# A change to a kernel

A Trainium2 kernel in Tile. Each change is traced through the code before it is run; then its result is given, and at the end why.

## The inputs

From the reference program:

~~~python
D_MODEL = 1024
BATCH = 1
SEQ = 1024
DEPTH = 2
N_MIXERS = 4
ALPHA = (2 * DEPTH) ** 0.25
BETA = (8 * DEPTH) ** -0.25
LN_EPS = 1e-5
ML_HEADS = 4
ML_DV = D_MODEL // ML_HEADS
ML_DK = ML_DV // 2
ML_CHUNK = 64
ML_IN = 2 * ML_HEADS * ML_DK + 2 * D_MODEL + 4 * ML_HEADS
GLA_HEADS = 4
GLA_DK = D_MODEL // 2 // GLA_HEADS
GLA_DV = D_MODEL // GLA_HEADS
GLA_RANK = 16
GLA_TAU = 16.0
GLA_CHUNK = 32
GLA_IN = 2 * GLA_HEADS * GLA_DK + 2 * D_MODEL + 2 * GLA_RANK
LRU_WIDTH = D_MODEL
LRU_BLOCKS = 4
LRU_BW = LRU_WIDTH // LRU_BLOCKS
CONV_WIDTH = 4
LRU_C = 8.0
LRU_IN = 2 * LRU_WIDTH
MLA_HEADS = 8
MLA_NOPE = 128
MLA_ROPE = 64
MLA_DV = 128
MLA_Q_RANK = 384
MLA_KV_RANK = 256
MLA_IN = MLA_Q_RANK + MLA_KV_RANK + MLA_ROPE
ROPE_THETA = 10000.0
Q_BLOCK = 128
N_EXPERTS = 16
EXPERT_FF = 1024
CAPACITY_FACTOR = 2
N_MLSTM = (DEPTH - 0 + N_MIXERS - 1) // N_MIXERS
N_GLA = (DEPTH - 1 + N_MIXERS - 1) // N_MIXERS
N_LRU = (DEPTH - 2 + N_MIXERS - 1) // N_MIXERS
~~~

The reference program's inputs, by name, type and shape:

~~~text
x: float32 [1, 1024, 1024]
positions: int32 [1, 1024]
mlstm_w_in: float32 [1, 1024, 3088]
mlstm_gate_b: float32 [1, 2, 2, 4]
mlstm_norm_g: float32 [1, 1024]
mlstm_w_out: float32 [1, 1024, 1024]
gla_w_in: float32 [1, 1024, 3104]
gla_gate_w: float32 [1, 2, 16, 512]
gla_gate_b: float32 [1, 2, 512]
gla_norm_g: float32 [1, 1024]
gla_w_out: float32 [1, 1024, 1024]
lru_w_in: float32 [0, 1024, 2048]
lru_conv_w: float32 [0, 4, 1024]
lru_conv_b: float32 [0, 1024]
lru_gate_a_w: float32 [0, 2, 4, 256, 256]
lru_gate_a_b: float32 [0, 2, 1024]
lru_gate_x_w: float32 [0, 2, 4, 256, 256]
lru_gate_x_b: float32 [0, 2, 1024]
lru_lambda: float32 [0, 2, 1024]
lru_w_out: float32 [0, 1024, 1024]
mla_w_in: float32 [0, 1024, 704]
mla_q_norm_g: float32 [0, 384]
mla_kv_norm_g: float32 [0, 256]
mla_w_uq: float32 [0, 384, 1536]
mla_w_ukv: float32 [0, 256, 2048]
mla_w_out: float32 [0, 1024, 1024]
moe_router: float32 [2, 1024, 16]
moe_w_gate: float32 [2, 16, 1024, 1024]
moe_w_up: float32 [2, 16, 1024, 1024]
moe_w_down: float32 [2, 16, 1024, 1024]
ln_g: float32 [2, 2, 1024]
ln_b: float32 [2, 2, 1024]
~~~

## The kernel

This version passes the check below. Parts that the changes do not touch are left out, as marked.

~~~python
import math
from contextlib import ExitStack
import numpy as np
import concourse.bass as bass
import concourse.tile as tile
from concourse import mybir
F32 = mybir.dt.float32
F32R = mybir.dt.float32r
BF = mybir.dt.bfloat16
I32 = mybir.dt.int32
U16 = mybir.dt.uint16
AF = mybir.ActivationFunctionType
ALU = mybir.AluOpType
AX = mybir.AxisListType
PSUM = bass.MemoryType.PSUM
DRAM = bass.MemoryType.DRAM
D = 1024
S = 1024
P = 128
NB = S // P
KC = D // P
# ... lines 22 to 24 left out
DV = 256
E = 16
CAP = 128
# ... lines 28 to 30 left out
BIG = -1.0e30
class Trunk:
# ... lines 33 to 35 left out
    def split(self, hi, lo, src, eng=None):
        return [self.nc.scalar.activation(hi, src, AF.Copy).ins,
                (eng or self.nc.vector).tensor_sub(lo, src, hi.bitcast(F32)).ins]
    def mm(self, out, l, r, start, stop):
        return self.nc.tensor.matmul(out, l, r, start=start, stop=stop).ins
    def rsqrt(self, pool, out, var, n, eps=EPS):
# ... lines 42 to 44 left out
        nc.vector.tensor_scalar(y.bitcast(I32), t.bitcast(I32), 1, None, op0=ALU.logical_shift_right)
        nc.vector.tensor_scalar(y.bitcast(I32), y.bitcast(I32), -1.0, 1597463007.0, op0=ALU.mult, op1=ALU.add)
        nc.vector.tensor_scalar(v, var, eps, -0.5, op0=ALU.add, op1=ALU.mult)
        for k in range(3):
# ... lines 49 to 53 left out
            nc.vector.scalar_tensor_tensor(out if k == 2 else y, t, 1.5, y, op0=ALU.add, op1=ALU.mult)
    def rsqrt_log(self, pool, out, var, scale, eps):
        nc = self.nc
        v, t, y = (pool.tile([P, 1], F32, name=f"rl_{c}", bufs=2) for c in "vty")
        nc.scalar.activation(t, var, AF.Ln, bias=self.eps[eps], scale=scale)
        nc.scalar.activation(y, t, AF.Exp, scale=-0.5)
        def newton():
            nc.vector.tensor_scalar(v, var, -0.5 * scale, -0.5 * eps, op0=ALU.mult, op1=ALU.add)
            nc.vector.scalar_tensor_tensor(t, y, v, y, op0=ALU.mult, op1=ALU.mult)
            nc.vector.scalar_tensor_tensor(out, t, 1.5, y, op0=ALU.add, op1=ALU.mult)
        return newton
    def consts(self):
        nc = self.nc
        cp = tp = self.cp
        jp = self.yp.tile([P, P], I32, name="y", bufs=6)
# ... lines 69 to 80 stand in the diff
        self.tri = cp.tile([P, P], BF, name="tri")
        nc.vector.tensor_scalar(self.tri, jp, 0.0, None, op0=ALU.is_ge)
        self.fold = cp.tile([2 * E, E], F32, name="fold")
        nc.vector.tensor_add(self.fold, self.ident[0:2 * E, 0:E], self.ident[0:2 * E, E:2 * E])
        self.slots = cp.tile([P, P], BF, name="slots")
        nc.gpsimd.iota(self.slots, pattern=[[1, P]], base=0, channel_multiplier=0,
                       allow_small_or_imprecise_dtypes=True)
        pi = tp.tile([P, 1], I32, name="pi")
        nc.gpsimd.iota(pi, pattern=[[0, 1]], base=0, channel_multiplier=1)
        self.pcol = cp.tile([P, 1], F32, name="pcol")
        nc.vector.tensor_copy(self.pcol, pi)
        y = lambda dt=F32: self.yp.tile([P, P], dt, name="y", bufs=6)
        j16, jf, same, low = y(I32), y(), y(), y()
        nc.vector.tensor_scalar(j16, jp, 15, None, op0=ALU.bitwise_and)
        nc.vector.tensor_scalar(same, j16, 0.0, None, op0=ALU.is_equal)
        nc.gpsimd.iota(j16, pattern=[[1, P]], base=0, channel_multiplier=0)
        nc.vector.tensor_scalar(j16, j16, 4, None, op0=ALU.logical_shift_right)
        j0 = tp.tile([P, 1], F32, name="j0")
        nc.vector.tensor_scalar(j0, self.pcol, 15.5, None, op0=ALU.is_le)
        nc.vector.tensor_copy(jf, j16)
        self.M = cp.tile([P, P], BF, name="M")
        nc.vector.scalar_tensor_tensor(low, jf, j0, same, op0=ALU.mult, op1=ALU.mult)
        nc.vector.tensor_copy(self.M, low)
        self.eps = {}
        for i, v in enumerate((EPS, EPS2)):
            self.eps[v] = cp.tile([P, 1], F32, name=f"eps{i}")
            nc.vector.memset(self.eps[v], v)
        j8 = tp.tile([P, 1], F32, name="j8")
        nc.vector.tensor_scalar(j8, j0, -8.0, 8.0, op0=ALU.mult, op1=ALU.add)
# ... lines 110 to 121 stand in the diff
            kw["space"] = space
        if side is not None:
            kw["side"] = side
        if space != DRAM:
            kw["reuse_waits"] = "tile"
        return self.tc.tile_pool(**kw)
    def pt(self, shape=(P, 4, P)):
        return self.pst.tile(list(shape), F32, name="pt", bufs=2)
    def bank(self, n=512):
        if self.po is None:
            return self.psp.tile([P, n], F32, name="pp", bufs=self.pps)
        self.nbank += 1
        return self.po.tile([P, n], F32, name="pq" if self.nbank % 4 > 1 else "po", bufs=2)
    def panel(self, w, c0):
# ... lines 136 to 138 left out
        hi = self.wp.tile([P, KC, P], F32R, name="whi", bufs=3)
        lo = self.wp.tile([P, KC, P], F32R, name="wlo", bufs=3)
        self.split(hi, lo, raw)
        return hi, lo
    def gate_panel(self, w):
# ... lines 144 to 146 left out
        hi = self.wp.tile([P, KC, P], F32R, name="whi", bufs=3)
        lo = self.wp.tile([P, KC, P], F32R, name="wlo", bufs=3)
# ... lines 149 to 156 left out
    def product_T(self, pan, parts=((0, 512), (512, 1024))):
        hi, lo = pan
        ps = [self.bank(b - a) for a, b in parts]
        xh, xl = self.xh, self.xl
# ... lines 161 to 166 left out
    def panel_v(self, w, h, eng=None):
        parts = []
        c0 = 1024 + h * DV
        for u in range(2):
# ... lines 171 to 173 left out
            lo = self.wp.tile([P, 4, DV], F32R, name="wlo", bufs=3)
# ... lines 175 to 177 left out
    def proj_v(self, parts, tb, v):
        ps = self.psp.tile([P, DV], F32, name="pp", bufs=self.pps)
        t = slice(tb * P, (tb + 1) * P)
        for c in range(KC):
            hi, lo = parts[c // 4]
            xh, xl = self.xh[c][:, t], self.xl[c][:, t]
# ... lines 184 to 197 left out
        for tb in range(NB):
            self.proj_v(pv, tb, v)
        return v
    def chunk_parts(self, src, n, scale=None):
        nc = self.nc
        hi = self.mp.tile([P, P], F32R, name=n + "h", bufs=self.ahead + 1)
        lo = self.mp.tile([P, P], F32R, name=n + "l", bufs=self.ahead + 1)
# ... lines 205 to 221 left out
    def qk_head(self, w, h, pq=None):
# ... lines 223 to 233 left out
    def head_norm(self, h, hs, mv):
        nc = self.nc
        sp = self.mp
        rs = sp.tile([P, NB], F32, name="hn_rs", bufs=2)
        self.rsqrt(sp, rs, mv[:, :, 1], NB)
        for tb in range(NB):
            nc.vector.tensor_scalar(hs[:, tb, :], hs[:, tb, :], mv[:, tb, 0:1], rs[:, tb:tb + 1],
                                    op0=ALU.subtract, op1=ALU.mult)
        y = [self.yp.tile([P, S], F32, name="y", bufs=6) if h < 3 else
             self.yp.tile([P, S], F32, name=f"rb{b}", bufs=1) for b in range(2)]
# ... lines 244 to 270 left out
    def mlstm_rows(self, pan, gb):
        nc = self.nc
        mp = self.mp
        T = lambda: self.yp.tile([P, S], F32, name="y", bufs=6)
        bias = mp.tile([P, 1], F32, name="gbias")
        nc.sync.dma_start(bias, gb)
        G = T()
        self.proj_T(pan, lambda u, ps: nc.scalar.activation(G[:, u], ps, AF.Identity, bias=bias))
        mk = self.yp.tile([P, S], BF, name="y", bufs=6)[0:36]
# ... lines 280 to 282 left out
        F, B, M, W = T()[0:36], T()[0:36], T()[0:36], T()[0:36]
        I = G[0:36]
        nc.vector.tensor_copy(F, G[64:100])
        nc.vector.scalar_tensor_tensor(B, F, -1.0, F, op0=ALU.mult, op1=ALU.max)
        nc.scalar.activation(B, B, AF.Exp, scale=-1.0)
        nc.scalar.activation(B, B, AF.Ln, bias=1.0)
        nc.vector.scalar_tensor_tensor(F, F, 0.0, B, op0=ALU.min, op1=ALU.subtract)
        nc.vector.tensor_tensor_scan(B, mk, F, 0.0, op0=ALU.mult, op1=ALU.add)
        nc.vector.tensor_tensor_scan(B[32:36, ::-1], mk[32:36, ::-1], F[32:36, ::-1], 0.0,
                                     op0=ALU.mult, op1=ALU.add)
        nc.vector.tensor_tensor_scan(M, F, I, 0.0, op0=ALU.add, op1=ALU.max)
        nc.vector.tensor_tensor_scan(M[32:36, ::-1], F[32:36, ::-1], I[32:36, ::-1], 0.0,
                                     op0=ALU.add, op1=ALU.max)
        U, R = I, B
# ... lines 297 to 308 left out
        def store(i, x):
            for d in range(2):
                nc.sync.dma_start(self.rw[i, d * H:(d + 1) * H, :], x[32 * d:32 * d + H])
# ... lines 312 to 318 left out
        nc.scalar.activation(M, M, AF.Exp, scale=-1.0)
# ... lines 320 to 330 left out
        sp = self.mp
# ... lines 332 to 400 left out
    def gla_gates(self, w_glr, gw, gb):
# ... lines 402 to 409 left out
        def weights(j, eng):
            raw = self.mp.tile([P, 2, P], F32, name="gr")
            eng.dma_start(raw, gw.rearrange("p (d h n) -> p d h n", d=2, h=H)[:, :, j])
            W = self.mp.tile([P, 2, P], F32R, name="gw")
# ... lines 414 to 416 left out
        W = weights(0, nc.gpsimd)
        B = self.mp.tile([P, 2 * H], F32, name="gb")
# ... lines 419 to 433 left out
        for i in range(2 * H):
# ... lines 435 to 454 left out
            if i % 2 and i < 7:
                W = weights(i // 2 + 1, nc.sync)
# ... lines 457 to 468 left out
    def gla_fast(self, h, q, k):
        nc = self.nc
        sp = self.mp
        qd, kd, gd = [], [], []
        for d in range(2):
            g = d * H + h
            la = self.la.pop(g)
            B = sp.tile([P, S], F32, name=f"wb{d}", bufs=1)
# ... lines 477 to 502 left out
    def gla_general(self, h, q, k):
        nc = self.nc
        sp = self.mp
# ... lines 506 to 512 left out
        for d in range(2):
            Q = self.yp.tile([P, S], F32, name=f"rb{d}", bufs=1)
            K = sp.tile([P, S], F32, name=f"wb{d}", bufs=1)
            T = sp.tile([P, S], F32, name="gT", bufs=1)
# ... lines 517 to 520 left out
            for lev in range(7):
# ... lines 522 to 535 left out
                T = T2
# ... lines 537 to 540 left out
    def level_masks(self):
        nc = self.nc
        sp = self.mp
# ... lines 544 to 547 left out
        nc.gpsimd.iota(x, pattern=[[1, P]], base=0, channel_multiplier=0)
        nc.gpsimd.iota(y, pattern=[[0, P]], base=0, channel_multiplier=1)
# ... lines 550 to 555 left out
    def gla_mix(self, h, q, k, v):
        nc = self.nc
        sp = self.mp
# ... lines 559 to 577 left out
        def step(i, d, x):
# ... lines 579 to 581 left out
            if i < NB - 1:
# ... lines 583 to 585 left out
                ge = lambda c: gd[d][:, c:c + 1]
# ... lines 587 to 611 left out
    def mixer(self, l, general=False):
# ... lines 613 to 619 left out
        with self.pool("mp", side="right") as self.mp, ExitStack() as ps:
            def psums():
                self.pps = 4 if l else 3
                self.psp = ps.enter_context(self.pool("psp", PSUM))
                self.psn = ps.enter_context(self.pool("psn", PSUM))
            if l == 0 or general:
                psums()
            else:
# ... lines 628 to 641 stand in the diff
                next(rows, None)
                v = self.v_head(w, 0, l)
            else:
                if general:
                    self.level_masks()
                if not general:
# ... lines 648 to 650 left out
                src = self.reload_x2() if general else self.ln2(0, False)
                x = next(src)
                gates = self.gla_gates(a["w_glr"], a["gla_gw"], a["gla_gb"])
                next(gates)
                def project(tb):
                    if tb == NB - 1:
                        next(gates)
# ... lines 658 to 660 left out
                for tb in range(NB):
                    if tb:
                        x = next(src)
                    for f in range(2):
                        pt = self.pt()
# ... lines 666 to 668 left out
                        ins = self.split(self.xhT[:, f * 4:f * 4 + 4, t], self.xlT[:, f * 4:f * 4 + 4, t], pt)
# ... lines 670 to 680 left out
                with (ExitStack() if general else self.tc.issue_after(self.last_row)):
                    pq = self.panel(w, 0)
# ... lines 683 to 710 left out
    def wout_chunk(self, w, c, pool, raw):
        nc = self.nc
        nc.sync.dma_start(raw, w[c * P:(c + 1) * P, :])
        hi = pool.tile([P, D], F32R, name="woh", bufs=4)
        lo = pool.tile([P, D], F32R, name="wol", bufs=4)
        g = self.ng[:, c:c + 1]
        nc.scalar.activation(hi, raw, AF.Copy, scale=g)
        nc.vector.scalar_tensor_tensor(lo, raw, g, hi.bitcast(F32), op0=ALU.mult, op1=ALU.subtract)
# ... lines 719 to 724 left out
        room = bl.tile([P, D], F32, name="xr", bufs=4)
# ... lines 726 to 737 left out
        pr = po.tile([P, 2 * E], F32, name="pm", bufs=1)
# ... lines 739 to 742 left out
    def out_block(self, l, tb, wo, bl, po, prev):
        nc, a = self.nc, self.a
        t = slice(tb * P, (tb + 1) * P)
        s = bl.tile([P, D], F32, name="xr", bufs=4)
        nc.sync.dma_start(s, (self.x2 if l else a["x"])[t, :])
# ... lines 748 to 753 left out
        ps = [self.bank() for _ in range(2)]
        st = self.bs.tile([P, 2, 6], F32, name="ln_st", bufs=2)
        halves = [slice(f * 512, (f + 1) * 512) for f in range(2)]
        steps = self.out_rest(tb, s, st, bl, po)
        def product(c, fs):
            wh, wl = wo[c]
            for (x, r, k) in ((yh, wh, 0), (yh, wl, 1), (yl, wh, 2)):
                for f in fs:
                    self.mm(ps[f], x[:, c, :], r[:, halves[f]], c == 0 and k == 0, c == KC - 1 and k == 2)
# ... lines 763 to 773 stand in the diff
                nc.vector.bn_stats(st[:, f, :], s[:, halves[f]])
            next(steps)
        else:
            for c in range(KC):
# ... lines 778 to 783 stand in the diff
                product(c, (1,))
                if c == 5:
                    next(steps)
                    next(prev)
            for i in (512, 768):
                add(slice(i, i + 256), 1)
            nc.vector.bn_stats(st[:, 1, :], s[:, halves[1]])
        return steps
    def out_rest(self, tb, s, st, bl, po):
        nc = self.nc
        t = slice(tb * P, (tb + 1) * P)
        last = tb == NB - 1
        xt = [self.xe.tile([P, KC, P], F32R, name=n) for n in ("ehi", "elo")]
        pl = po.tile([2 * E, P], F32, name="pl", bufs=1)
        mv = self.bs.tile([P, 2], F32, name="ln_mv", bufs=2)
        rs = self.bs.tile([P, 1], F32, name="ln_rs", bufs=2)
        def turn(f, n=4):
            for j in range(f * 4, f * 4 + 4, n):
                pt = self.pt((P, n, P))
                for i in range(n):
                    nc.tensor.transpose(pt[:, i, :], s[:, (j + i) * P:(j + i + 1) * P], self.ident)
                ins = self.split(xt[0][:, j:j + n, :], xt[1][:, j:j + n, :], pt)
            return ins
        def logits(f):
            for k in range(2):
                for c in range(f * 4, f * 4 + 4):
                    self.mm(pl, self.wrs[:, c, :], xt[k][:, c, :], c + k == 0, c + k == KC)
        if last:
            turn(0)
            yield
            logits(0)
            hi = turn(1, 2)
            nc.vector.bn_aggr(mv, st)
# ... lines 817 to 822 stand in the diff
            self.rsqrt(self.bs, rs, mv[:, 1:2], 1)
            yield
            turn(0)
            turn(1)
            yield
            logits(0)
            logits(1)
        ls = self.bs.tile([2 * E, P], F32, name="ls", bufs=2)
        nc.scalar.activation(ls, pl, AF.Copy)
        pm = po.tile([P, E], F32, name="pm", bufs=1)
        nc.tensor.matmul(pm, ls, self.fold, start=True, stop=True)
        lg = self.rq.tile([P, E], F32, name="lg", bufs=2)
        nc.vector.scalar_tensor_tensor(lg, self.rc[:, 0:E], mv[:, 0:1], pm, op0=ALU.mult, op1=ALU.subtract)
        nc.vector.scalar_tensor_tensor(lg, lg, rs, self.rc[:, E:], op0=ALU.mult, op1=ALU.subtract, reverse1=True)
        m = self.bs.tile([P, 1], F32, name="sm_m", bufs=2)
        nc.vector.tensor_reduce(m, lg, axis=AX.X, op=ALU.max, negate=True)
        z = self.bs.tile([P, 1], F32, name="sm_z", bufs=2)
        self.exp = nc.scalar.activation(lg, lg, AF.Exp, bias=m, accum_out=z).ins
        nc.vector.reciprocal(z, z)
        rep = self.rq.tile([P, 8, E], F32, name="rep", bufs=1)
        nc.vector.tensor_scalar(rep, lg[:, None, :].to_broadcast([P, 8, E]), z, None, op0=ALU.mult)
        aff = self.aff[:, tb, :]
        def rows():
# ... lines 846 to 851 stand in the diff
            low = lambda: nc.vector.tensor_scalar(self.al[:, t], w[:, 0::2], 32767, None, op0=ALU.bitwise_and)
            if last:
                self.fill.append(low)
            else:
                low()
# ... lines 857 to 866 stand in the diff
                nc.vector.tensor_sub(tmp, tmp, aux[:, :, k])
            nc.vector.tensor_copy(aux[:, :, 4], tmp)
        def row(k, u):
            y = s[:, u]
            if k == 0:
                nc.vector.scalar_tensor_tensor(y, y, mv[:, 0:1], self.g1t[:, u], op0=ALU.subtract, op1=ALU.mult)
            else:
                nc.vector.scalar_tensor_tensor(y, y, rs, self.b1t[:, u], op0=ALU.mult, op1=ALU.add)
        def store(eng):
            self.stored = eng.dma_start(self.x1[t, :], s).ins
            if not last:
                eng.dma_start(self.acc[t, :], s)
        if last:
            self.fill += [gates] + [lambda k=k, i=i: row(k, slice(i, i + 256)) for k in range(2) for i in range(0, D, 256)]
            self.store = store
        else:
            gates()
            for k in range(2):
                row(k, slice(0, D))
            store(nc.gpsimd if tb > 4 else nc.sync)
        yield
# ... lines 888 to 902 stand in the diff
        for n in range(2):
            ks = range(12, -1, -3)
            inds = bp.tile([P, 6], BF, name="inds", bufs=2)
            def cands(i, last=False):
                if i == 0:
                    return self.c0
                c = self.pt((P, 1))
                self.mm(c, self.M, self.jv[:, 0:1], True, False)
                if last:
                    self.mm(c, self.M, self.jv[:, 1:2], False, False)
                for m in range(i):
                    self.mm(c, self.G, inds[:, m:m + 1], False, m == i - 1)
                return c
            for i, k in enumerate(ks):
                cnt = bp.tile([P, 1], F32, name="cnt", bufs=2)
                ins = nc.vector.tensor_scalar(junk, x, cands(i), None, op0=ALU.is_ge, op1=ALU.add, accum_out=cnt)
                if n == 1 and i == 0:
                    thr = bp.tile([P, 1], F32, name="thr")
                    with self.tc.issue_after(ins.ins):
                        nc.vector.tensor_scalar(thr, gt, -0.5, CAP - 0.5 - S / 2, op0=ALU.mult, op1=ALU.add)
                ins = nc.vector.tensor_scalar(inds[:, i:i + 1], cnt, thr, 2.0 ** (k - 3), op0=ALU.is_ge, op1=ALU.mult)
                if self.fill:
                    with self.tc.issue_after(ins.ins):
                        self.fill.pop(0)()
                    if not self.fill:
                        self.store(nc.gpsimd)
            c = cands(len(ks), True)
            if n == 0:
                nb = bp.tile([P, 1], F32, name="nb")
                ins = nc.vector.tensor_scalar(nb, c, -1.0, -0.5, op0=ALU.mult, op1=ALU.add)
                gt = bp.tile([P, 1], F32, name="gt")
                nc.scalar.activation(bl.tile([P, S], BF, name="xr", bufs=4), x, AF.Sign, bias=nb, accum_out=gt)
                with self.tc.issue_after(ins.ins):
                    nc.vector.scalar_tensor_tensor(self.al, x, c, self.al, op0=ALU.is_equal, op1=ALU.mult)
            hb = bp.tile([P, 1], I32, name=f"half{n}")
            nc.vector.tensor_scalar(hb, c, 1.0 if n else 32768.0, None, op0=ALU.mult)
            half.append(hb)
            x = self.al
        lo = bp.tile([P, 1], I32, name="lo")
# ... lines 942 to 970 stand in the diff
            self.mm(pt, self.ones, self.ones[:, None, :].to_broadcast([P, 4, P]), True, True)
    def rows_of(self, e, oh, idx, gate):
        nc = self.nc
        for c in range(NB):
            nc.vector.tensor_scalar(oh[:, c, :], self.slots, self.pos[:, c, e:e + 1], None, op0=ALU.is_equal)
        pi = self.pt((P, 5))
        for c in range(NB):
            self.mm(pi, oh[:, c, :], self.aux[:, c, e, :], c == 0, c == NB - 1)
        with nc.allow_low_precision(reason="whole numbers below 1024"):
            nc.vector.tensor_reduce(idx, pi[:, 0:2], axis=AX.X, op=ALU.add)
        self.last_gate = nc.vector.tensor_reduce(gate, pi[:, 2:5], axis=AX.X, op=ALU.add).ins
        return idx, gate
# ... lines 983 to 999 left out
            return self.ring1.tile([P, 2, D], F32, name="raw1", bufs=self.R1)
        return self.new2[self.order[k - self.R1]]()
    def fetch(self, n, eng=None):
        for _ in range(n):
# ... lines 1004 to 1009 left out
    def weights(self, eng=None):
        raw, done = self.raws.pop(0)
        self.nhalf += 1
        hi, lo = (self.xe.tile([P, D], F32R, name=n) if self.nhalf % 3 == 1 else
                  self.ep.tile([P, D], F32R, name=n, bufs=2) for n in ("ehi", "elo"))
        self.ends = self.split(hi, lo, raw, eng)
        return hi, lo, done
    def experts(self, ep, pe):
# ... lines 1018 to 1020 left out
        parts = lambda n: [ep.tile([P, KC, P], F32R, name=n + i, bufs=1) for i in ("hi", "lo")]
        self.ep = ep
        first = {"xg": new("xg"), "x": parts("x")}
        slots = {n: new(n) for n in ("hg", "hhi", "hlo", "oe")}
# ... lines 1025 to 1032 left out
        def gather(e):
# ... lines 1034 to 1040 left out
            ins = nc.gpsimd.indirect_dma_start(out=xg, out_offset=None, in_=self.x1,
# ... lines 1042 to 1048 left out
        def transposed(x, n):
            hi, lo = first.pop(n, None) or parts(n)
            for f in range(2):
                pt = self.pt()
# ... lines 1053 to 1065 left out
        def product(x, between=None):
            ps = pair()
            for kc in range(KC):
                hi, lo, done = ready.pop(0) if ready else self.weights()
                for (l, r, k) in ((x[0], hi, 0), (x[1], hi, 1), (x[0], lo, 2)):
                    for f in range(2):
                        ins = self.mm(ps[f], l[:, kc, :], r[:, f * 512:(f + 1) * 512],
# ... lines 1073 to 1093 left out
        def parts_of(o, names, bufs):
            hi, lo = (ep.tile([P, D], F32R, name=n, bufs=bufs) for n in names)
# ... lines 1096 to 1111 left out
        ins = self.stored
        for i in range(2):
            with after(ins):
                ins = lead(i)
        with after(ins):
            ins = gather(0)
        for i in range(2, 4):
            with after(ins):
                ins = lead(i)
# ... lines 1121 to 1165 left out
    def ln2(self, l, final):
        nc, a = self.nc, self.a
        sp = self.lp if final else self.mp
        if final:
            gt, bt = self.ln2_rows(l, lambda i: sp.tile([P, D], F32, name=f"gb{i}"))
            junk = sp.tile([P, D], F32, name="junk")
            xs = [sp.tile([P, D], F32, name="x", bufs=8) for _ in range(NB)]
        else:
# ... lines 1174 to 1176 left out
            junk = hs[:, :D]
            gt, bt = self.gb2
        for tb, x in enumerate(xs[NP:], NP):
# ... lines 1180 to 1196 left out
        def norm(tb, m, rs, newton):
# ... lines 1198 to 1207 left out
            nc.vector.scalar_tensor_tensor(x, x, m[:, 0:1], gt, op0=ALU.add, op1=ALU.mult)
            newton()
            self.after = nc.vector.scalar_tensor_tensor(x, x, rs, bt, op0=ALU.mult, op1=ALU.add).ins
        ready, todo = [stats(0)], iter(range(1, NB))
        def run_ahead(n):
            while len(ready) < n:
                b = next(todo, None)
                if b is None:
                    return
                ready.append(stats(b))
        for tb, x in enumerate(xs):
            if tb >= NP:
                run_ahead(3)
            norm(tb, *ready.pop(0))
            if tb < NP:
# ... lines 1223 to 1229 stand in the diff
            return self.yp.tile([P, S], F32, name=f"rb{i}", bufs=1)
        return self.mp.tile([P, S], F32, name=f"wb{i - 2}", bufs=1)
    def reload_x2(self):
        for tb in range(NB):
            x = self.yp.tile([P, D], F32, name="y", bufs=6)
            self.nc.sync.dma_start(x, self.x2[tb * P:(tb + 1) * P, :])
            yield x
    def layer(self, l, general=False):
# ... lines 1238 to 1240 left out
        with right:
            self.yp = right.enter_context(self.pool("yp", side="right"))
            with left:
# ... lines 1244 to 1246 left out
                self.xlT = xp.tile([P, KC, S], F32R, name="xl")
# ... lines 1248 to 1252 left out
                for n, shape in (("pm", [P, 2 * E]), ("pl", [2 * E, P])):
                    po.tile(shape, F32, name=n)
                for n in ("pq", "po"):
                    po.tile([P, 512], F32, name=n, bufs=2)
# ... lines 1257 to 1260 left out
                wo = [self.wout_chunk(a[p + "_w_out"][0], c, self.br,
                                      self.wp.tile([P, D], F32, name="wraw", bufs=2)) for c in range(4)]
                self.gate_apply(7, l == 1, self.product_T(self.pan3))
            self.ring1 = self.lst.enter_context(self.pool("ring1"))
            self.rp = self.lst.enter_context(self.pool("rp"))
            self.xe = self.lst.enter_context(self.pool("xe"))
            self.rq = rq = rows.enter_context(self.pool("rq"))
# ... lines 1268 to 1277 stand in the diff
                nc.gpsimd.tensor_copy(self.aux[:, :, :, 1], self.pcol[:, :, None].to_broadcast([P, NB, E]))
                self.router(l, bl, po)
                self.g1t = self.bcast_row(bl.tile([P, D], F32, name="g1t"), a["ln_g"][l, 0])
                self.b1t = self.bcast_row(bl.tile([P, D], F32, name="b1t"), a["ln_b"][l, 0])
                units = list(self.weight_units(l))
# ... lines 1283 to 1295 stand in the diff
        pe = self.pe.enter_context(self.pool("pe", PSUM, "right"))
        with self.pool("ring2", side="right") as self.ring2, self.pool("ep", side="right") as ep:
            new = lambda i: self.ring2.tile([P, 2, D], F32, name=f"raw2{i}")
            first = [new(i) for i in range(self.R2)]
            self.new2 = [lambda i=i, f=[t]: f.pop() if f else new(i) for i, t in enumerate(first)]
            self.fetch(self.R2)
            self.experts(ep, pe)
        self.lst.close()
    def decay_flag(self):
        nc = self.nc
# ... lines 1306 to 1319 stand in the diff
        nc, tc = self.nc, self.tc
        self.lst, self.po = ExitStack(), None
        self.cp = self.ctx.enter_context(self.pool("consts"))
        self.dp = self.ctx.enter_context(self.pool("dr", DRAM))
        self.pst = self.ctx.enter_context(self.pool("pst", PSUM))
        self.x1 = self.dp.tile([S, D], F32, name="x1")
        self.x2 = self.dp.tile([S, D], F32, name="x2")
# ... lines 1327 to 1338 stand in the diff
    g = lambda n: np.ascontiguousarray(np.asarray(inputs[n]))
    a = {}
    x = g("x")[0]
    a["x"] = x
    a["xT"] = np.ascontiguousarray(x.T)
    w = g("mlstm_w_in")
    a["mlstm_w_in"] = w
    wg = np.zeros((D, 16), np.float32)
# ... lines 1347 to 1384 left out
~~~

## The check

Each version is built for the chip and then run in the instruction-level simulator with its race detector on. The run must end, and the outputs must be finite and agree with the reference within bounds. A version can fail by a data race, a semaphore race, a deadlock, NaN or inf, wrong values, a read of memory that it has not written, or a refusal by the build. The simulator fills memory that was never written with NaN and refuses most reads of bytes that still belong to an earlier tile. Tile gives a tile its slot at its first write; tiles of one tag take their slots in the order in which the code first writes them, while other ready work may be reordered; a deadlock over slots is found when the kernel is built.

## Change 1, to the kernel above

~~~diff
--- before.py
+++ after.py
@@ -69,12 +69,9 @@
         nc.gpsimd.iota(jp, pattern=[[1, P]], base=0, channel_multiplier=-1)
         self.ident = cp.tile([P, P], F32, name="ident")
         nc.vector.tensor_scalar(self.ident, jp, 0.0, None, op0=ALU.is_equal)
-        self.bigm = []
+        self.big_masks(jp)
         self.onem = []
-        for d, (bad, ok) in enumerate(((ALU.is_lt, ALU.is_ge), (ALU.is_gt, ALU.is_le))):
-            m = self.mp.tile([P, P], F32, name=f"bigm{d}")
-            nc.vector.tensor_scalar(m, jp, 0.0, BIG, op0=bad, op1=ALU.mult)
-            self.bigm.append(m)
+        for d, ok in enumerate((ALU.is_ge, ALU.is_le)):
             m = cp.tile([P, P], F32, name=f"onem{d}")
             nc.vector.tensor_scalar(m, jp, 0.0, None, op0=ok)
             self.onem.append(m)
@@ -110,12 +107,35 @@
         nc.vector.tensor_scalar(same, same, j8, None, op0=ALU.mult)
         self.G = cp.tile([P, P], BF, name="G")
         nc.vector.scalar_tensor_tensor(self.G, low, -7.0, same, op0=ALU.mult, op1=ALU.add)
-        self.jv = cp.tile([P, 2], BF, name="jv")
-        for i, v in enumerate((4096.0, -0.125)):
+        self.jv = cp.tile([P, 5], BF, name="jv")
+        for i, v in enumerate((4096.0, -0.125, 2048.0, 7.5, -0.5)):
             nc.vector.tensor_scalar(self.jv[:, i:i + 1], j0, v, None, op0=ALU.mult)
         nc.vector.tensor_scalar(pi, pi, 4, None, op0=ALU.logical_shift_right)
         self.c0 = cp.tile([P, 1], F32, name="c0")
         nc.vector.tensor_scalar(self.c0, pi, 4096.0, None, op0=ALU.mult)
+    def big_masks(self, jp):
+        self.bigm = []
+        for d, bad in enumerate((ALU.is_lt, ALU.is_gt)):
+            m = self.mp.tile([P, P], F32, name=f"bigm{d}")
+            self.nc.vector.tensor_scalar(m, jp, 0.0, BIG, op0=bad, op1=ALU.mult)
+            self.bigm.append(m)
+    def search_consts(self, bl):
+        nc = self.nc
+        self.sc = self.dp.tile([P, P + 29], F32, name="sc")
+        R = bl.tile([P, D], F32, name="xr", bufs=4)
+        y, w = R[:, 0:P + 29], R[:, 160:168]
+        z, d = R[:, 192:220].bitcast(I32), R[:, 256:256 + P].bitcast(I32)
+        nc.gpsimd.iota(d, pattern=[[1, P]], base=P, channel_multiplier=-1)
+        nc.gpsimd.iota(z[:, 0:8], pattern=[[-16, 8]], base=0, channel_multiplier=1)
+        nc.gpsimd.iota(z[:, 8:12], pattern=[[2, 4]], base=-28, channel_multiplier=0)
+        nc.gpsimd.iota(z[:, 12:28], pattern=[[-2, 16]], base=8191, channel_multiplier=0)
+        nc.vector.tensor_scalar(d, d, 15, None, op0=ALU.bitwise_and)
+        nc.vector.tensor_scalar(y[:, 0:P], d, 0.0, 2.0, op0=ALU.is_equal, op1=ALU.mult)
+        nc.vector.tensor_scalar(w, z[:, 0:8], 15.5, None, op0=ALU.is_le)
+        nc.vector.scalar_tensor_tensor(y[:, P:P + 8], z[:, 0:8], -0.5, w, op0=ALU.is_ge, op1=ALU.mult)
+        nc.vector.tensor_copy(y[:, P + 8:P + 28], z[:, 8:28])
+        nc.vector.tensor_scalar(y[:, P + 28:P + 29], self.pcol, 15.5, -15.0, op0=ALU.is_le, op1=ALU.mult)
+        nc.sync.dma_start(self.sc, y)
     def pool(self, name, space=None, side=None):
         kw = dict(name=name, bufs=1)
         if space is not None:
@@ -628,14 +648,20 @@
                 self.pps = 2
                 self.psp = ps.enter_context(self.pool("psp", PSUM))
             if l == 0:
-                self.ones = self.cp.tile([P, P], BF, name="ones")
-                nc.vector.memset(self.ones, 1.0)
+                if not self.full:
+                    self.ones = self.cp.tile([P, P], BF, name="ones")
+                    nc.vector.memset(self.ones, 1.0)
                 pg = self.gate_panel(a["w_gate0"])
                 self.warm(8)
                 self.load_x(0, 4)
                 pq = self.panel(w, 0)
                 self.load_x(4, 8)
-                self.consts()
+                if self.full:
+                    jp = self.yp.tile([P, P], I32, name="y", bufs=6)
+                    nc.gpsimd.iota(jp, pattern=[[1, P]], base=0, channel_multiplier=-1)
+                    self.big_masks(jp)
+                else:
+                    self.consts()
                 rows = self.mlstm_rows(pg, a["gate_b0"])
                 next(rows)
                 q, k = self.qk_head(w, 0, pq)
@@ -763,11 +789,15 @@
         def add(u, f):
             nc.vector.scalar_tensor_tensor(s[:, u], s[:, u], ALPHA, ps[f][:, u.start - f * 512:u.stop - f * 512],
                                            op0=ALU.mult, op1=ALU.add)
+        def search(c):
+            if not self.full and (tb, c) in ((6, 0), (6, 2), (6, 7), (7, 3), (7, 7)):
+                next(self.search)
         if tb < NB - 1:
             for c in range(KC):
                 product(c, (0, 1))
                 if c in (1, 3, 7) and prev is not None:
                     next(prev, None)
+                search(c)
             for f in range(2):
                 add(halves[f], f)
             for f in range(2):
@@ -778,6 +808,7 @@
                 product(c, (0,))
                 if c in (1, 4):
                     next(prev)
+                search(c)
             add(halves[0], 0)
             nc.vector.bn_stats(st[:, 0, :], s[:, halves[0]])
             for c in range(KC):
@@ -817,6 +848,8 @@
             with self.tc.issue_after(hi[0]):
                 newton = self.rsqrt_log(self.bs, rs, mv[:, 1:2], 1.0, EPS)
             newton()
+            if not self.full:
+                next(self.search)
             logits(1)
         else:
             nc.vector.bn_aggr(mv, st)
@@ -846,6 +879,12 @@
             pt = self.pt((P, P))
             nc.tensor.transpose(pt, rep.rearrange("p j e -> p (j e)"), self.ident)
             w = pt.bitcast(U16)
+            if not self.full:
+                if last:
+                    self.last_rows = w[:, 1::2]
+                else:
+                    nc.vector.tensor_copy(self.ah[:, t], w[:, 1::2])
+                return
             top = self.rq.tile([P, P], U16, name="top", bufs=2)
             nc.vector.tensor_scalar(top, w[:, 0::2], 15, None, op0=ALU.logical_shift_right)
             ins = nc.vector.scalar_tensor_tensor(self.ah[:, t], w[:, 1::2], 2.0, top, op0=ALU.mult, op1=ALU.add)
@@ -857,10 +896,13 @@
         self.fill = []
         if last:
             rows()
+            if not self.full:
+                self.copied = nc.vector.tensor_copy(aff, rep[:, 0, :]).ins
         aux = self.aux[:, tb]
         tmp = self.rq.tile([P, E], F32, name="tmp", bufs=2)
         def gates():
-            nc.vector.tensor_copy(aff, rep[:, 0, :])
+            if self.full or not last:
+                nc.vector.tensor_copy(aff, rep[:, 0, :])
             nc.vector.tensor_scalar(tmp, aff, 1.0 / ALPHA, None, op0=ALU.mult)
             for k in (2, 3):
                 nc.vector.tensor_copy(aux[:, :, k], tmp)
@@ -888,15 +930,154 @@
         if not last:
             rows()
         yield
-    def route(self, bl):
-        nc = self.nc
-        bp = self.rp
+    def route(self, l, bl):
+        nc = self.nc
         self.nhalf = 0
         with self.tc.issue_after(self.exp):
             self.pre = self.weights(nc.gpsimd)
         with self.tc.issue_after(self.ends[0]):
             self.tc.keep_in_program_order(nc.scalar.preload_act_table_set("silu_and_others"))
         aff = self.aff
+        pt = (self.threshold_full if self.full else self.threshold)(bl)
+        ge = self.rq.tile([P, NB, 2, E], BF, name="ge")
+        tmp = self.rq.tile([P, NB, E], F32, name="tmp8")
+        bad = self.rq.tile([P, 2, E], F32, name="bad")
+        def ranks(u, n):
+            Tb = pt[:, None, u].to_broadcast([P, NB, n])
+            g = ge[:, :, :, u]
+            nc.vector.tensor_tensor(g[:, :, 0, :], aff[:, :, u], Tb, op=ALU.is_gt)
+            nc.vector.tensor_tensor(g[:, :, 1, :], aff[:, :, u], Tb, op=ALU.is_equal)
+            pc = self.pt((P, NB, 2, n))
+            self.mm(pc, self.tri, g, True, False)
+            for c in range(NB - 1):
+                m = NB - 1 - c
+                self.mm(pc[:, c + 1:], self.ones, g[:, c:c + 1].to_broadcast([P, m, 2, n]), False, False)
+            for c in range(NB):
+                self.mm(pc[:, :, 1, :], self.ones, g[:, c:c + 1, 0, :].to_broadcast([P, NB, n]), False, c == NB - 1)
+            pos, t = self.pos[:, :, u], tmp[:, :, u]
+            nc.vector.tensor_mul(pos, pc[:, :, 0, :], g[:, :, 0, :])
+            nc.vector.tensor_mul(t, pc[:, :, 1, :], g[:, :, 1, :])
+            nc.vector.scalar_tensor_tensor(pos, pos, -1.0, t, op0=ALU.add, op1=ALU.add)
+            return pc
+        def certify(u, pc):
+            nc.vector.tensor_scalar(bad[:, 0, u], pc[:, NB - 1, 0, :], CAP - 0.5, None, op0=ALU.is_ge)
+            nc.vector.tensor_scalar(bad[:, 1, u], pc[:, NB - 1, 1, :], CAP - 0.5, None, op0=ALU.is_lt)
+        pc = ranks(slice(0, 1), 1)
+        self.rows0 = self.rows_of(0, bl.tile([P, NB, P], BF, name="xr", bufs=4),
+                                  self.rp.tile([P, 1], I32, name="half0"), self.rp.tile([P, 1], F32, name="nb"))
+        with self.tc.issue_after(self.last_gate):
+            if not self.full:
+                certify(slice(0, 1), pc)
+            pc = ranks(slice(1, E), E - 1)
+            if not self.full:
+                certify(slice(1, E), pc)
+                nc.vector.tensor_reduce(self.bad[:, l:l + 1], bad, axis=AX.XY, op=ALU.max)
+    def presearch(self, bl):
+        nc = self.nc
+        sp = self.rq
+        tile = lambda n, w=4, dt=F32: sp.tile([P, w], dt, name=n)
+        cst = tile("cst", 29)
+        nc.sync.dma_start(cst, self.sc[:, P:])
+        same = sp.tile([P, P], F32, name="same")
+        nc.sync.dma_start(same, self.sc[:, 0:P])
+        self.same, self.cst = same, cst
+        junk = sp.tile([P, 6 * P], BF, name="alj")
+        inds = self.inds = tile("pinds", 4, BF)
+        nb, sg = tile("pnb", 1), tile("psg", 1)
+        def moved(i, end=None):
+            c = self.po.tile([P, 1], F32, name="pm", bufs=1)
+            self.mm(c, self.M, self.jv[:, 2:3], True, False)
+            if end is not None:
+                self.mm(c, self.M, end, False, False)
+            for m in range(i):
+                self.mm(c, self.G, inds[:, m:m + 1], False, m == i - 1)
+            return c
+        for i, (k, n) in enumerate(((11, 5), (8, 5), (5, 6), (2, 6))):
+            if i:
+                nc.scalar.activation(nb, moved(i), AF.Copy, scale=-1.0, bias=0.5)
+            else:
+                nc.scalar.activation(nb, self.c0, AF.Copy, scale=-0.5, bias=0.5)
+            nc.scalar.activation(junk[:, :n * P], self.ah[:, :n * P], AF.Sign, bias=nb, accum_out=sg)
+            thr = (2.0 * CAP / NB - P) * n - 1.0
+            nc.gpsimd.tensor_scalar(inds[:, i:i + 1], sg, thr, 2.0 ** (k - 3), op0=ALU.is_ge, op1=ALU.mult)
+            yield
+        nbm, s4, cm, c6 = tile("pnbm"), tile("ps4"), tile("pcm"), tile("pc6")
+        nc.scalar.activation(nb, moved(4, self.jv[:, 3:4]), AF.Copy, scale=-1.0, bias=0.5)
+        nc.scalar.activation(nbm, cst[:, 8:12], AF.Identity, scale=-1.0, bias=nb)
+        nc.gpsimd.tensor_scalar(cm, nbm, -1.0, 0.5, op0=ALU.mult, op1=ALU.add)
+        for m in range(4):
+            nc.scalar.activation(junk, self.ah[:, :6 * P], AF.Sign, bias=nbm[:, m:m + 1], accum_out=s4[:, m:m + 1])
+        neg = self.neg = tile("pneg")
+        nc.gpsimd.tensor_scalar(neg, s4, -0.5, CAP - 0.5 - 3 * P, op0=ALU.mult, op1=ALU.add)
+        self.cm = cm
+        yield
+        scr = sp.tile([P, P], BF, name="pjk")
+        for m in range(4):
+            nc.vector.tensor_scalar(scr, self.ah[:, 6 * P:7 * P], cm[:, m:m + 1], None, op0=ALU.is_ge, op1=ALU.add,
+                                    accum_out=c6[:, m:m + 1])
+        nc.vector.tensor_sub(neg, neg, c6)
+        self.scr = scr
+        yield
+    def threshold(self, bl):
+        nc = self.nc
+        R = bl.tile([P, D], F32, name="xr", bufs=4)
+        cst, same, inds, scr = self.cst, self.same, self.inds, self.scr
+        mask = cst[:, 0:8]
+        def fill(ins, n=1):
+            for _ in range(n):
+                if self.fill:
+                    with self.tc.issue_after(ins):
+                        self.fill.pop(0)()
+                    if not self.fill:
+                        self.store(nc.gpsimd)
+        c = self.po.tile([P, 1], F32, name="pm", bufs=1)
+        self.mm(c, self.M, self.jv[:, 2:3], True, False)
+        for m in range(4):
+            self.mm(c, self.G, inds[:, m:m + 1], False, False)
+        self.mm(c, self.M, self.jv[:, 4:5], False, False)
+        self.mm(c, same, cst[:, 28:29], False, False)
+        Dt = self.po.tile([P, P], F32, name="pq", bufs=2)
+        nc.tensor.transpose(Dt, self.aff.rearrange("p a e -> p (a e)"), self.ident)
+        fill(self.copied)
+        c7, J = R[:, 504:508], R[:, 508:509]
+        for m in range(4):
+            nc.vector.tensor_scalar(scr, self.last_rows, self.cm[:, m:m + 1], None, op0=ALU.is_ge, op1=ALU.add,
+                                    accum_out=c7[:, m:m + 1])
+        nc.vector.scalar_tensor_tensor(R[:, 512:516], c7, 0.0, self.neg, op0=ALU.add, op1=ALU.is_ge, accum_out=J)
+        self.mm(c, same, J, False, True)
+        hi, xl = R[:, 0:64].bitcast(U16), R[:, 64:192].bitcast(I32)
+        nc.vector.tensor_scalar(hi, Dt.bitcast(U16)[:, 1::2], 65534, None, op0=ALU.bitwise_and)
+        nc.vector.tensor_scalar(xl, Dt.bitcast(I32), 131071, None, op0=ALU.bitwise_and)
+        t1, t2, BD = R[:, 516:520], R[:, 520:524], R[:, 320:416]
+        nc.vector.scalar_tensor_tensor(t1, c7, 4096.0, self.neg, op0=ALU.add, op1=ALU.subtract)
+        nc.vector.scalar_tensor_tensor(t2, t1, 4096.0, t1, op0=ALU.is_lt, op1=ALU.mult)
+        nc.vector.tensor_mul(BD[:, 64:96].rearrange("p (j m) -> p j m", m=4), mask[:, :, None].to_broadcast([P, 8, 4]),
+                             t2[:, None, :].to_broadcast([P, 8, 4]))
+        mk, V = R[:, 192:320], R[:, 496:504]
+        nc.vector.scalar_tensor_tensor(mk, hi, c, xl, op0=ALU.is_equal, op1=ALU.mult)
+        nc.vector.max(V, mk)
+        ins = nc.vector.tensor_mul(BD[:, 0:64].rearrange("p (j m) -> p j m", m=8), mask[:, :, None].to_broadcast([P, 8, 8]),
+                                   V[:, None, :].to_broadcast([P, 8, 8]))
+        r = self.po.tile([P, 96], F32, name="pl", bufs=1)
+        self.mm(r, same, BD, True, True)
+        hb, lo, T = R[:, 524:525].bitcast(I32), R[:, 525:526].bitcast(I32), R[:, 526:527]
+        nc.vector.tensor_scalar(hb, c, 65536.0, None, op0=ALU.mult)
+        fill(ins.ins)
+        mx, top, buf, v = R[:, 527:528], R[:, 480:496], R[:, 416:480], R[:, 528:529]
+        nc.vector.max(top[:, 0:8], r[:, 0:64])
+        nc.vector.match_replace(buf, top[:, 0:8], r[:, 0:64], 0.0)
+        nc.vector.max(top[:, 8:16], buf)
+        nc.vector.tensor_reduce(mx, r[:, 64:96], axis=AX.X, op=ALU.max)
+        nc.vector.scalar_tensor_tensor(R[:, 530:546], cst[:, 12:28], mx, top, op0=ALU.is_equal, op1=ALU.mult, accum_out=v)
+        nc.vector.tensor_scalar(lo, v, 0.5, None, op0=ALU.mult)
+        ins = nc.vector.tensor_tensor(T.bitcast(I32), hb, lo, op=ALU.bitwise_or)
+        fill(ins.ins, 9)
+        pt = self.pt((P, P))
+        nc.tensor.transpose(pt, T.to_broadcast([P, P]), self.ident)
+        return pt
+    def threshold_full(self, bl):
+        nc = self.nc
+        bp = self.rp
         junk = bl.tile([P, S], BF, name="xr", bufs=4)
         half = []
         x, thr = self.ah, CAP - 0.5
@@ -942,29 +1123,7 @@
         nc.vector.tensor_tensor(lo, half[0], half[1], op=ALU.bitwise_or)
         pt = self.pt((P, P))
         nc.tensor.transpose(pt, lo.bitcast(F32).to_broadcast([P, P]), self.ident)
-        ge = self.rq.tile([P, NB, 2, E], BF, name="ge")
-        tmp = self.rq.tile([P, NB, E], F32, name="tmp8")
-        def ranks(u, n):
-            Tb = pt[:, None, u].to_broadcast([P, NB, n])
-            g = ge[:, :, :, u]
-            nc.vector.tensor_tensor(g[:, :, 0, :], aff[:, :, u], Tb, op=ALU.is_gt)
-            nc.vector.tensor_tensor(g[:, :, 1, :], aff[:, :, u], Tb, op=ALU.is_equal)
-            pc = self.pt((P, NB, 2, n))
-            self.mm(pc, self.tri, g, True, False)
-            for c in range(NB - 1):
-                m = NB - 1 - c
-                self.mm(pc[:, c + 1:], self.ones, g[:, c:c + 1].to_broadcast([P, m, 2, n]), False, False)
-            for c in range(NB):
-                self.mm(pc[:, :, 1, :], self.ones, g[:, c:c + 1, 0, :].to_broadcast([P, NB, n]), False, c == NB - 1)
-            pos, t = self.pos[:, :, u], tmp[:, :, u]
-            nc.vector.tensor_mul(pos, pc[:, :, 0, :], g[:, :, 0, :])
-            nc.vector.tensor_mul(t, pc[:, :, 1, :], g[:, :, 1, :])
-            nc.vector.scalar_tensor_tensor(pos, pos, -1.0, t, op0=ALU.add, op1=ALU.add)
-        ranks(slice(0, 1), 1)
-        self.rows0 = self.rows_of(0, bl.tile([P, NB, P], BF, name="xr", bufs=4),
-                                  bp.tile([P, 1], I32, name="half0"), bp.tile([P, 1], F32, name="nb"))
-        with self.tc.issue_after(self.last_gate):
-            ranks(slice(1, E), E - 1)
+        return pt
     def warm(self, n):
         pt = self.pt()
         for _ in range(n):
@@ -1223,7 +1382,7 @@
                 run_ahead(2)
             if tb + 1 == NP:
                 self.pe.close()
-            nc.sync.dma_start((self.out if final else self.x2)[tb * P:(tb + 1) * P, :], x)
+            nc.sync.dma_start((self.out if l else self.x2)[tb * P:(tb + 1) * P, :], x)
             yield x
     def stage(self, i):
         if i < 2:
@@ -1268,10 +1427,12 @@
             with self.pool("bs") as self.bs, self.pool("bl") as bl, self.pool("bw") as bw:
                 wo += [self.wout_chunk(a[p + "_w_out"][0], c, bw, bl.tile([P, D], F32, name="xr", bufs=4))
                        for c in range(4, 8)]
+                self.rp.tile([P, 16], F32, name="pad")
                 self.pos = self.rp.tile([P, NB, E], F32, name="pos")
                 self.aux = self.rp.tile([P, NB, E, 5], BF, name="aux")
                 self.ah = rq.tile([P, S], U16, name="ah")
-                self.al = rq.tile([P, S], U16, name="al")
+                if self.full:
+                    self.al = rq.tile([P, S], U16, name="al")
                 self.aff = rq.tile([P, NB, E], F32, name="aff")
                 for c in range(NB):
                     nc.gpsimd.memset(self.aux[:, c, :, 0], float(c * P))
@@ -1283,13 +1444,17 @@
                 self.lead = [units.pop(i) for i in sorted(self.apart, reverse=True)][::-1]
                 self.units, self.nfetch, self.raws = iter(units), 0, []
                 prev = None
+                if not self.full:
+                    if l == 0:
+                        self.search_consts(bl)
+                    self.search = self.presearch(bl)
                 for tb in range(NB):
                     prev = self.out_block(l, tb, wo, bl, po, prev)
                     if tb == 1:
                         self.fetch(self.R1)
                 for _ in prev:
                     pass
-                self.route(bl)
+                self.route(l, bl)
             rows.close()
             self.po = None
         self.pe = ExitStack()
@@ -1306,14 +1471,18 @@
         with self.pool("fl") as fp:
             m = fp.tile([P, 1], F32, name="fl_m")
             nc.vector.tensor_reduce(m, self.gend, axis=AX.XY, op=ALU.min)
+            b = fp.tile([P, 1], F32, name="fl_b")
+            nc.vector.tensor_reduce(b, self.bad, axis=AX.X, op=ALU.max)
+            nc.vector.tensor_mul(b, b, self.ident[:, P - 1:P])
+            nc.vector.scalar_tensor_tensor(m, b, -2.0, m, op0=ALU.mult, op1=ALU.add)
             pt = self.pt((1, P))
             nc.tensor.transpose(pt, m, self.ident)
             r = fp.tile([1, 1], F32, name="fl_r")
             nc.vector.tensor_reduce(r, pt, axis=AX.X, op=ALU.min)
             nc.vector.tensor_scalar(self.flag, r, self.limit, None, op0=ALU.is_lt)
-    def finish(self):
+    def finish(self, l=1):
         with self.pool("lp") as self.lp:
-            for _ in self.ln2(1, True):
+            for _ in self.ln2(l, True):
                 pass
     limit = math.exp(-60.0)
     def run(self):
@@ -1327,12 +1496,17 @@
         self.acc = self.dp.tile([S, D], F32, name="acc")
         self.gend = self.cp.tile([P, 2 * H, NB], F32, name="gend")
         self.flag = self.cp.tile([1, 1], I32, name="flag")
+        self.bad = self.cp.tile([P, 2], F32, name="bad")
+        self.full = False
         self.layer(0)
         self.layer(1)
         self.decay_flag()
         self.finish()
         rv = nc.values_load(self.flag, min_val=0, max_val=1)
         with tc.If(rv > 0):
+            self.full = True
+            self.layer(0)
+            self.finish(0)
             self.layer(1, general=True)
             self.finish()
 def layout(inputs):
~~~

### Trace

1. The diff, hunk by hunk.
 - `consts`: `bigm` moves to `big_masks(jp)`; `jv` widens from 2 to 5 columns.
 - `search_consts(bl)`: new DRAM tile `sc` of 128 by 157, built in one `xr` slot.
 - `mixer`: on the `full` pass, `ones` and `consts` are skipped and only `big_masks` is redone.
 - `out_block`: `search(c)` advances `presearch`.
 - `out_rest`: one more `next(self.search)`, `last_rows` kept in PSUM, `aff` copied early as `copied`.
 - `route`: `threshold` or `threshold_full`, then `ranks`, `rows_of`, and the new `certify`.
 - `presearch`/`threshold`: tags `pm`, `pq`, `pl`, `pt`, several `rq` tiles, one `xr`.
 - `layer`, `decay_flag`, `run`: `pad`, conditional `al`, `bad`, and a fallback of both layers.

2. `search_consts` regions in R: y 0:157, w 160:168, z 192:220, d 256:384. These are disjoint. The two-sided test on `z[:, 0:8]` gives the mask p//16 == j. Every column of `y` that `nc.sync.dma_start(self.sc, y)` sends is written: 0:128, 128:136, 136:156 and 156. `sc` is written in layer 0 and read by `presearch` in both layers. Closed by those writes.

3. Is `ah` written before each search round? For blocks 0 to 5, `rows()` runs on the `next(prev, None)` at c = 7 of the following block. At (6,0) and (6,2), blocks 0 to 4 are written, and the rounds read n = 5 blocks. At (6,7), `next(prev, None)` precedes `search(c)`, so block 5 is written and n = 6 is met. (7,3) and (7,7) also read 6 blocks. The sixth advance, in `out_rest` of block 7, reads `6 * P:7 * P`. Block 6's rows come from `next(prev)` at c == 5 of the second loop, and the sixth advance follows on the next resume of `steps`. There are six nexts and six yields, so no StopIteration arises.

4. Search arithmetic. Start candidates are 2048·j. The 16-bit head of 1.0 is 16256, below 8·2048. Round threshold: (32 − 128)·n − 1 = −96n − 1. A Sign sum is 2·count − 128n, so the test is count ≥ 16n − 0.5. After four rounds the slope is 2048 − 7·(256 + 32 + 4 + 0.5) = 0.5 per j. Column 7.5 makes it 8, and four offsets −28 + 2m give 32 candidates spaced by 2. In `threshold`, −0.5 cancels the slope, `same` (value 2) times −15 over the first 16 partitions gives −30, and 2·J selects the highest passing candidate. With a count of 127 above, `mx` is 8192 + 254 − 255 = 8191, the first entry of `cst[:, 12:28]`, which selects the largest of `top`. The values are consistent.

5. Operands in `threshold`. `last_rows`, `Dt` and `r` are read from PSUM by VectorE, one PSUM tensor input each; `mk` takes `c` as a pointer scalar beside two SBUF tensors. The Trainium skill's PSUM page allows 16-bit reads at element-aligned addresses and excludes pointer scalars from the one-tensor limit. The GpSimd `tensor_scalar` calls touch only SBUF. `BD` is written on 64:96 and 0:64 before `self.mm(r, same, BD, True, True)`. No illegal operand shows.

6. `fill` for the last block holds `gates` and 8 row pieces, 9 in all. The calls pop 1, 1, then up to 9, so the list empties and `self.store` runs once. `aff` of block 7 is written by `copied` before the transpose into `Dt`. Closed by `self.copied = nc.vector.tensor_copy(aff, rep[:, 0, :]).ins`.

7. Tags `pm`, `pl`, `pq`. Each `moved` tile is read by one activation and released. The last `pm` of `out_rest` is read by `lg` before `c` is written. `pl` is read by `ls` before `r`. `pq` slots free after `add`. Does the open group in `c` clash with `Dt`? They are different tiles and so different banks. Closed.

8. Tag `pt`: `return self.pst.tile(list(shape), F32, name="pt", bufs=2)`, so two slots whatever the shape. Is the number of live tiles still at most two in `route`? In code order:
 - A: the tile returned by `threshold`. It is read through `Tb = pt[:, None, u]` by both `ranks` calls, so it lives until `ranks(slice(1, E), E - 1)`.
 - B: `pc` of `ranks(slice(0, 1), 1)`. In the old code its last readers were the `tensor_mul` lines inside `ranks`.
 - C: `pi = self.pt((P, 5))` in `rows_of`, first written by `self.mm(pi, oh[:, c, :], ...)`.
 - Dd: `pc` of the second `ranks`.
 `last_rows` is a tile before A, its readers already done in `threshold`.

9. The new reader of B is `certify(slice(0, 1), pc)`, which reads `pc[:, NB - 1, 0, :]` and `pc[:, NB - 1, 1, :]`. It is traced after `rows_of`, inside `with self.tc.issue_after(self.last_gate)`. `last_gate` is the `tensor_reduce(gate, pi[:, 2:5], ...)`, which reads C on VectorE. `certify` is also on VectorE, so each of its instructions receives an edge from `last_gate`.

10. Can C get a slot? C's first matmul needs A or B released. A is released only after the second `ranks` compares, which lie in the same `issue_after` block and so follow `last_gate`. B is released only after `certify`, which follows `last_gate`. `last_gate` needs C's matmuls. So C waits on B (or A), both wait on `last_gate`, and `last_gate` waits on C. Reordering cannot break this, since apart from C's wait for a slot every edge is a data dependence or an explicit `issue_after` edge.

11. Does some condition avoid it? `certify` is guarded by `if not self.full`, and `run` sets `self.full = False` before `self.layer(0)`, so the first `route` takes this path. Without `certify`, B would be free after its `tensor_mul` readers and C would take its slot; that is the old sequence. The second `certify` alone would be harmless: A and C are finished by then and no further tile is asked for within `route`.

12. Remaining places, briefly. `self.bad` gets columns 0 and 1 from the two layers' `tensor_reduce`, before `decay_flag` reads it. The fallback reruns layer 0 and `finish(0)`, whose `self.out if l else self.x2` writes `x2` for `l = 0`. Space: `al` and `top` give up 2304 bytes in `rq` on the normal path; the new tiles take a similar amount, and the total cannot be formed from the printed lines.

13. Weighing. The search arithmetic, the order of the rounds and the operand rules hold. The slot cycle over `pt` (two slots, three tiles live through `rows_of`) is certain on every schedule and is met while slots are allocated for layer 0. The build should therefore report a deadlock before anything runs.

Verdict before the run: it deadlocks (chance of passing: 4 in 100).

### Result

The version deadlocked.

~~~text
DeadlockException: Deadlock detected!
Tile raw1_6395 (needed by I-6396, InstDMACopy from kernel.py::1167) is waiting for a slot of tag 'raw1' (without tag= or offset=, a tile's tag is its name) of pool 'ring1' (bufs=6); all of that tag's slots are held by raw1_5168, raw1_5170, raw1_5172, raw1_5174, raw1_5176, raw1_5178.
Tile ehi_6493 (needed by I-6495, InstActivation from kernel.py::37) is waiting for a slot of tag 'ehi' (without tag= or offset=, a tile's tag is its name) of pool 'xe' (bufs=1); all of that tag's slots are held by ehi_6204.
Tile pt_6297 (needed by I-6298, InstMatmult from kernel.py::40) is waiting for a slot of tag 'pt' (without tag= or offset=, a tile's tag is its name) of pool 'pst' (bufs=2); all of that tag's slots are held by pt_6259, pt_6266.
Tile raw211_6720 (needed by I-6721, InstDMACopy from kernel.py::1167) is waiting for a slot of tag 'raw211' (without tag= or offset=, a tile's tag is its name) of pool 'ring2' (bufs=1); all of that tag's slots are held by raw211_6362.
Tile raw210_6742 (needed by I-6743, InstDMACopy from kernel.py::1167) is waiting for a slot of tag 'raw210' (without tag= or offset=, a tile's tag is its name) of pool 'ring2' (bufs=1); all of that tag's slots are held by raw210_6361.
Tile raw29_6764 (needed by I-6765, InstDMACopy from kernel.py::1167) is waiting for a slot of tag 'raw29' (without tag= or offset=, a tile's tag is its name) of pool 'ring2' (bufs=1); all of that tag's slots are held by raw29_6360.
Tile raw28_6786 (needed by I-6787, InstDMACopy from kernel.py::1167) is waiting for a slot of tag 'raw28' (without tag= or offset=, a tile's tag is its name) of pool 'ring2' (bufs=1); all of that tag's slots are held by raw28_6359.
Tile raw23_6813 (needed by I-6814, InstDMACopy from kernel.py::1167) is waiting for a slot of tag 'raw23' (without tag= or offset=, a tile's tag is its name) of pool 'ring2' (bufs=1); all of that tag's slots are held by raw23_6354.
[cut]
~~~

## Trying a fix

Steps 8 to 10 found this. pt_6297, wanted by matmul I-6298, is likely C (`pi`). The holders pt_6259 and pt_6266 fit A and B. `certify(slice(0, 1), pc)` must precede `rows_of`, freeing B. The other printed waits likely follow; the message is cut.

~~~diff
--- before.py
+++ after.py
@@ -964,9 +964,9 @@
             nc.vector.tensor_scalar(bad[:, 1, u], pc[:, NB - 1, 1, :], CAP - 0.5, None, op0=ALU.is_lt)
         pc = ranks(slice(0, 1), 1)
+        if not self.full:
+            certify(slice(0, 1), pc)
         self.rows0 = self.rows_of(0, bl.tile([P, NB, P], BF, name="xr", bufs=4),
                                   self.rp.tile([P, 1], I32, name="half0"), self.rp.tile([P, 1], F32, name="nb"))
         with self.tc.issue_after(self.last_gate):
-            if not self.full:
-                certify(slice(0, 1), pc)
             pc = ranks(slice(1, E), E - 1)
             if not self.full:
~~~

`certify` now reads B before `pi` is first written and carries no edge from `last_gate`, so B's slot goes to `pi`, and `pi`'s slot goes to the second `pc` after `last_gate`. At most two `pt` tiles live at once. No tile or byte is added. The risk is a second fault that the build never reached, in the fallback's slots, the new search's ordering or its values; the printed lines show none. Chance of passing: 83 in 100.

The patched version passed the check.

The run confirms that the cycle over `pt` is gone and that no second fault shows in the check, with the patched version not run on a chip. The patch cures the fault for the check. It gives up only the deferral of the first `certify`: its two VectorE instructions now precede `rows_of`. Copying the two certified columns to SBUF before `rows_of` would also free the tile, but was not tried.

## Why change 1 failed

Tag `pt` has two slots: `name="pt", bufs=2`. A tile keeps its slot up to its last reader, so no reader may stand behind work that itself needs that slot. The rule rests on the code's `bufs=2` and on the build's deadlock report. In the passing kernel the first `pc` died at its `tensor_mul` readers inside `ranks`, before `rows_of` asked for `pi`, so only the threshold tile was held across `last_gate`.

On a chip. The build stops while the instructions are being ordered, so no program exists and nothing reaches a chip.

The trace in hindsight. Step 10 decided it, from the tile list of step 8 and the edge of step 9.

Step 12 is false at "give up 2304 bytes": `al` is 1024 × 2 = 2048 bytes per partition and `top`, with `bufs=2`, is 2 × 256 = 512, so 2560. Its finding that the space total cannot be formed from the printed lines stands.

The failing version never ran, so it tested none of the values of steps 2 to 7. The patched version keeps those lines unchanged and passed, which shows no fault in them within the check.

To carry over. When a change adds a later reader to a tile, count the tiles of its tag that are live up to that reader, and check whether a data dependence or an explicit edge such as `issue_after` puts the reader behind work that needs a slot of that tag when no other slot can come free.
